# A change to a kernel

A Trainium2 kernel in raw Bass. Each change is traced through the code before it is run; then its result is given, and at the end why.

## The inputs

From the reference program:

~~~python
D_MODEL = 1024
BATCH = 1
SEQ = 128
DEPTH = 4
DEC_BATCH = 1
DEC_SEQ = 512
PAST_LEN = 128
GRID_W = 64
N_MIXERS = 4
HEAD_DIM = 64
N_HEADS = D_MODEL // HEAD_DIM
N_KV = N_HEADS // 4
GQA_GROUP = N_HEADS // N_KV
DIFF_HEADS = D_MODEL // (2 * HEAD_DIM)
POOL_WINDOWS = (2, 4, 8, 16)
POOL_GROUPS = len(POOL_WINDOWS)
POOL_CH = D_MODEL // POOL_GROUPS
WINDOW = 128
Q_BLOCK = 128
D_FF = ((8 * D_MODEL // 3 + 127) // 128) * 128
CONV_W = 3
ROPE_THETA = 10000.0
EPS = 1e-6
NEG = -1e30
N_POOL = (DEPTH + 3) // 4
N_GQA = (DEPTH + 2) // 4
N_DIFF = (DEPTH + 1) // 4
N_WIN = DEPTH // 4
kernel_name = "hybrid_dit_prefix_ctx_step"
F32 = jnp.float32
~~~

The reference program's inputs, by name, type and shape:

~~~text
x_prompt: float32 [1, 128, 1024]
x_sample: float32 [1, 512, 1024]
cache_gqa_k: float32 [1, 1, 128, 4, 64]
cache_gqa_v: float32 [1, 1, 128, 4, 64]
cache_diff_k: float32 [1, 1, 128, 8, 2, 64]
cache_diff_v: float32 [1, 1, 128, 8, 128]
cache_win_k: float32 [1, 1, 128, 4, 64]
cache_win_v: float32 [1, 1, 128, 4, 64]
c: float32 [1, 1024]
c_ctx: float32 [1024]
norm1_g: float32 [4, 1024]
norm2_g: float32 [4, 1024]
w_mod: float32 [4, 1024, 6144]
b_mod: float32 [4, 6144]
ffn_w_in: float32 [4, 1024, 5632]
ffn_conv_w: float32 [4, 3, 5632]
ffn_conv_b: float32 [4, 5632]
ffn_w_out: float32 [4, 2816, 1024]
pool_w: float32 [1, 4, 256, 256]
pool_scale: float32 [1, 1024]
gqa_w_qkv: float32 [1, 1024, 1536]
gqa_q_norm: float32 [1, 64]
gqa_k_norm: float32 [1, 64]
gqa_w_o: float32 [1, 1024, 1024]
diff_w_qkv: float32 [1, 1024, 3072]
diff_q_norm: float32 [1, 64]
diff_k_norm: float32 [1, 64]
diff_lambda_q1: float32 [1, 64]
diff_lambda_k1: float32 [1, 64]
diff_lambda_q2: float32 [1, 64]
diff_lambda_k2: float32 [1, 64]
diff_sub_norm: float32 [1, 128]
diff_w_o: float32 [1, 1024, 1024]
win_w_qkv: float32 [1, 1024, 1536]
win_q_norm: float32 [1, 64]
win_k_norm: float32 [1, 64]
win_sink: float32 [1, 16]
win_w_o: float32 [1, 1024, 1024]
~~~

## The kernel

This version passes the check below. Parts that the changes do not touch are left out, as marked.

~~~python
import math
from contextlib import ExitStack
import numpy as np
import concourse.bass as bass
from concourse import mybir
F32 = mybir.dt.float32
F32R = mybir.dt.float32r
ALU = mybir.AluOpType
ACT = mybir.ActivationFunctionType
AX_X = mybir.AxisListType.X
ds = bass.ds
P = 128
D_MODEL = 1024
SEQ = 128
DEC_SEQ = 512
PAST = 128
DEPTH = 4
# ... lines 18 to 21 left out
GROUP = HEADS // KV_HEADS
# ... lines 23 to 29 left out
KT = D_MODEL // P
NT = (SEQ + DEC_SEQ) // P
CTX0, LAT0 = 1, SEQ + 2
COLS = SEQ + DEC_SEQ + 4
HALF = COLS // 2
BANK = 512
UNITS = 8
UNIT = 512
# ... lines 38 to 48 left out
FFN_CHUNK = [FIRST_CHUNK[l] + MIX_CHUNKS[l] for l in range(DEPTH)]
# ... lines 50 to 60 left out
B_H = B_XT + 4 * KT * COLS
B_W = B_H + 2 * 4 * KT * COLS
B_WO = B_W + 3 * 4 * UNITS * UNIT
B_N = B_WO + 3 * 4 * 2 * D_MODEL
B_C = B_N + 4 * NT * 3 * D_MODEL
def tile_col(j):
    return CTX0 if j == 0 else LAT0 + (j - 1) * P
# ... lines 68 to 71 left out
        self.eng, self.sem, self.n, self.loop = eng, sem, 0, 0
# ... lines 73 to 79 left out
def program(nc, t):
    with ExitStack() as ctx:
# ... lines 82 to 84 left out
        def const(name, shape, dtype=F32):
            size = 4 * int(np.prod(shape[1:]))
            place[0] += -place[0] % 32
            place[0] += size
            return at(name, shape, dtype, place[0] - size)
        def sem(name):
            return ctx.enter_context(nc.semaphore(name))
# ... lines 92 to 96 left out
        h_hi = at("h_hi", [P, KT, COLS], F32R, B_H)
        h_lo = at("h_lo", [P, KT, COLS], F32R, B_H + 4 * KT * COLS)
        W = 4 * UNITS * UNIT
        w_stage = at("w_stage", [P, UNITS, UNIT], F32, B_W)
        w_hi = at("w_hi", [P, UNITS, UNIT], F32R, B_W + W)
        w_lo = at("w_lo", [P, UNITS, UNIT], F32R, B_W + 2 * W)
# ... lines 103 to 106 left out
        M = 4 * 2 * KT * 2 * P
        m_stage = [at(f"m_stage{i}", [P, 2, KT, 2 * P], F32, B_N + i * M) for i in range(2)]
        C = 4 * COLS + -4 * COLS % 32
        u_raw = [at(f"u_raw{i}", [P, COLS], F32, B_N + M + i * C) for i in range(2)]
# ... lines 111 to 113 left out
        B_NORM = B_N + M + 8 * C
        sq_sum = at("sq_sum", [P, COLS], F32, B_NORM)
        sq = [at(f"sq{i}", [P, COLS], F32, B_NORM + (1 + i) * C) for i in range(2)]
# ... lines 117 to 153 left out
        KQ_CACHE, KQ_KC, KQ_QC, KQ_Q = 4, 5, 6, 7
# ... lines 155 to 163 left out
        ident = const("ident_sb", [P, P])
        ident_r = const("ident_r", [P, P], F32R)
        mask_r = const("mask_r", [P, 2, P], F32R)
        vec = const("vec_sb", [P, V_ALL])
        row = const("row_sb", [P, R_ALL])
        ones2 = const("ones2", [P, 2])
        ones = const("ones", [P, P])
        sq_tok = const("sq_tok", [P, NT])
        minus_half = const("minus_half", [P, HEADS])
        cond = const("cond", [P, KT, 32])
        mod_sums = const("mod_sums", [P, 4, 2])
        mod = [const(f"mod{i}", [P, 48, 2]) for i in range(2)]
        mod_a = const("mod_a", [P, KT, 2])
        pool_gate = const("pool_gate", [P, KT, 2])
        ms = const("ms", [P, NT])
        rs = const("rs", [P, NT])
        qms = [const(f"qms{i}", [P, 8]) for i in range(2)]
        qrs = [const(f"qrs{i}", [P, 8]) for i in range(2)]
        k_cache_d = [const(f"k_cache_d{i}", [P, P]) for i in range(2)]
        sub_c = const("sub_c", [P, 1])
        msd = const("msd", [P, 10, 4])
        rsd = const("rsd", [P, 10, 4])
        nsink = const("nsink", [P, HEADS])
        top = [const(f"top{i}", [P, 4]) for i in range(3)]
        shift = [const(f"shift{i}", [P, 4]) for i in range(3)]
        total = [const(f"total{i}", [P, 4]) for i in range(3)]
        sink_e = [const(f"sink_e{i}", [P, 4]) for i in range(3)]
        norm = [const(f"norm{i}", [P, 4]) for i in range(3)]
        lam = const("lam", [P, 4])
        lam_tmp = const("lam_tmp", [P, DH])
        mark = const("mark", [P, 8])
        assert place[0] <= nc.sbuf_usable_end, (place[0], nc.sbuf_usable_end)
        psA = ctx.enter_context(nc.psum_tensor("psA", [P, 4, BANK], F32))
        psB = ctx.enter_context(nc.psum_tensor("psB", [P, 4, BANK], F32))
# ... lines 198 to 211 left out
        s_dve = sem("dve_steps")
# ... lines 213 to 217 left out
        s_wlo = sem("w_lo_ready")
        s_wused = sem("w_used")
# ... lines 220 to 223 left out
        s_mod = sem("mod_computed")
        s_modok = sem("mod_ready")
        s_sq = sem("squares_ready")
        s_sqsum = sem("squares_added")
# ... lines 228 to 234 stand in the diff
        s_h = sem("h_ready")
        s_u = sems("u_evacuated", DEPTH)
        s_conv = sems("conv_done", DEPTH)
        s_silu = sems("silu_done", DEPTH)
        s_gate = sems("gate_done", DEPTH)
        s_ghi = sems("g_hi_ready", DEPTH)
        s_g = sems("g_ready", DEPTH)
        s_o = sems("ffn_out_computed", DEPTH)
        s_oadd = sems("ffn_out_added", DEPTH)
        s_mx = {0: sem("pool_out_computed")}
        s_mxadd = sems("mix_out_added", DEPTH)
# ... lines 246 to 291 left out
        def wused_after(cg, units):
            return UNITS * cg + units
        OUT_LAT = psB[:, 3, :]
        ATT_DONE = {1: KT, 2: 10, 3: KT}
        NORMED = {0: []}
        for l in (1, 2, 3):
            heads = 4 * [8] if l == 2 else [8, 8, KV_HEADS]
            NORMED[l] = [(c, j, n) for c, n in enumerate(heads) for j in range(NT)]
# ... lines 300 to 305 left out
        UNIT_AT = {(("c", h) if j == 0 else (h, j)): u for u, (h, j) in enumerate(UNITS_G)}
        SLOTS = range(-1, len(UNITS_G) + 9)
        KEY_PREP, QCTX_PREP, QUERY_PREP, PV_CTX, PV_PARTS = {}, {}, {}, {}, {}
        for g in range(KV_HEADS):
            first = UNIT_AT[GROUP * g, 1]
            QCTX_PREP[first - 1] = g
            QUERY_PREP[first + 2] = 2 * g + 1
            PV_CTX[UNIT_AT["c", g] + 4] = g
            if g < KV_HEADS - 1:
                QUERY_PREP[first + 10] = 2 * g + 2
                KEY_PREP[first + 12], KEY_PREP[first + 14] = (g + 1, 0), (g + 1, 1)
        for d in range(KT):
            for i, kt in enumerate((CACHE_TILE, 1, 2, 3, 4)):
                PV_PARTS[UNIT_AT[2 * d + 1, NT - 1] + 4 + i] = (d, kt)
        def g_uses():
            order = [(("k", 0, 0), 0, "ad"), (("k", 0, 1), 1, "ad"), (("q", 0), 2, "ad")]
            taken = [key for key, _, _ in order]
# ... lines 323 to 474 left out
        def attention_pe(pe, l):
# ... lines 476 to 546 left out
            def cache_probs_t(u):
# ... lines 548 to 554 left out
                pe.transpose(g_bank("pc", h, j), probs[u % 3][:, cache:cache + P], ident[:, :]).then_inc(s_t[l], 1)
# ... lines 556 to 616 left out
        def attention_diff_pe(pe, l):
# ... lines 618 to 704 left out
            pe.transpose(d_bank("g")[:, 0:P], row[:, R_SUB:R_SUB + P], ident[:, :]).then_inc(s_t[l], 1)
# ... lines 706 to 718 left out
        def attention_act(act, own, l):
            kv = qkv[3]
            def take(dst, src, *key):
                g_filled(act, l, *key)
                act.activation(dst, src, ACT.Copy).then_inc(s_ta[l], 1)
# ... lines 724 to 753 left out
            def exp(u):
# ... lines 755 to 765 left out
                src, shape = g_scores(l, u)
# ... lines 767 to 784 left out
            def out_hi(d):
                act.wait_ge(s_pv[l], d + 1)
                act.activation(h_hi[:, d, LAT0:LAT0 + DEC_SEQ], OUT_LAT, ACT.Copy).then_inc(s_ohi[l], 1)
# ... lines 788 to 805 left out
        def attention_diff_act(act, own, l):
            def exp(u):
                h, j = UNITS_D[u]
                for m in range(2):
# ... lines 810 to 813 left out
                    if j:
                        src = psA[:, 2 * m:2 * m + 2, 0:(NT * P) // 2]
                        dst = probs_d[u % 3][m][:, :].rearrange("p (a n) -> p a n", a=2)
                    else:
                        src, dst = psA[:, 2 * m, 0:P], probs_d[u % 3][m][:, 0:P]
                    act.activation(dst, src, ACT.Exp, bias=shift[u % 3][:, m:m + 1], scale=SCALE,
                                   accum_out=total[u % 3][:, m:m + 1]).then_inc(s_e[l], 1)
            def take_probs(u):
# ... lines 822 to 827 left out
                act.activation(ptd[h % 2][:, 0:NT - 1, (j - 1) * P:j * P],
                               d_bank("p", h, j).rearrange("p (a n) -> p a n", n=P), ACT.Copy).then_inc(s_ta[l], 1)
            def squares(kind, i):
                if kind == "l":
# ... lines 832 to 834 left out
                    src = out_d[:, :]
                else:
# ... lines 837 to 839 left out
                    src = out_c[:, 4 * i:4 * i + 4, :].rearrange("p a n -> p (a n)")
                act.activation(out_sq[kind == "c"][:, :], src, ACT.Square).then_inc(s_osqa, 1)
            def out_hi(kind, i):
                d_taken(act, "bc", kind, i)
                if kind == "l":
                    dst, src = h_hi[:, i, LAT0:LAT0 + DEC_SEQ], out_y[:, :]
                else:
                    dst = h_hi[:, 4 * i:4 * i + 4, CTX0:CTX0 + SEQ]
                    src = out_y[:, :].rearrange("p (a n) -> p a n", n=P)
                act.activation(dst, src, ACT.Copy).then_inc(s_ohi[l], 1)
# ... lines 850 to 875 left out
        def pool_pe(pe, product, mod_raw, mod_raw_sum):
# ... lines 877 to 906 left out
            def mix(d, out, cols):
                g, n = d // 2, slice(d % 2 * P, (d % 2 + 1) * P)
                for k in range(2):
# ... lines 910 to 912 left out
                    if k == 0:
                        first = ins
                return first, ins
            def mix_lat(d):
                if d % 2 == 0:
                    pe.wait_ge(s_minlo, d + 2)
                    pe.wait_ge(s_wlo, 4 * (d // 4) + 4)
                pe.wait_ge(s_mxadd[0], max(1, d - 1)) if d >= 2 else pe.wait_ge(s_avc, 5)
                first, ins = mix(d, psB[:, 2 + d % 2, :], (LAT0, LAT0 + DEC_SEQ))
                if d % 4 == 2:
                    first.then_inc(s_wused, 2)
                if d % 4 == 3:
                    ins.then_inc(s_wused, 2)
# ... lines 926 to 995 left out
        def pool_act(act, own, split_w, square):
# ... lines 997 to 1001 left out
            def copy_ones(g):
                act.wait_ge(s_av, g + 1)
                act.activation(ones_avg[:, g, :], psB[:, 3 - g % 2, :], ACT.Copy).then_inc(s_avc, 1)
# ... lines 1005 to 1008 left out
            act.activation(ones_avg_ctx[:, :, :].rearrange("p a n -> p (a n)"), psB[:, 2, :], ACT.Copy).then_inc(s_avc, 1)
# ... lines 1010 to 1015 left out
            for half in range(2):
                u = slice(4 * half, 4 * half + 4)
                act.wait_ge(s_w[half], 16)
                act.activation(w_hi[:, u, 0:2 * P], w_stage[:, u, 0:2 * P], ACT.Copy).then_inc(s_whi, 4)
            for d in range(KT):
                if d % 4 == 0:
                    act.wait_ge(s_minx, d // 4 + 1)
                    act.activation(h_hi[:, d:d + 4, CTX0:CTX0 + SEQ], mixed_ctx[:, :, :], ACT.Copy).then_inc(s_minxhi, 1)
                act.wait_ge(s_min, d + 1)
                act.activation(h_hi[:, d, LAT0:LAT0 + DEC_SEQ], mixed_in[d % 2][:, :], ACT.Copy).then_inc(s_minhi, 1)
# ... lines 1026 to 1031 left out
        def pool_gpsimd(pool, own):
            for j in range(NT):
                pool.wait_ge(s_yms, j + 1)
                pool.tensor_tensor(rs[:, j:j + 1], ms[:, j:j + 1], minus_half[:, 0:1], ALU.pow).then_inc(s_yrs, 1)
# ... lines 1036 to 1051 left out
        def pool_dve(dve, own, lo_w, mod_raw_copy, mod_raw_bias):
# ... lines 1053 to 1084 left out
            def mean(j):
                dve.wait_ge(s_xsq, j + 1)
                dve.tensor_scalar(ms[:, j:j + 1], sq_tok[:, j:j + 1], 1.0 / D_MODEL, EPS, ALU.mult, ALU.add).then_inc(s_yms, 1)
# ... lines 1088 to 1112 left out
            def pool_w_lo(half):
                u = slice(4 * half, 4 * half + 4)
                dve.wait_ge(s_whi, 4 * half + 4)
                dve.tensor_tensor(w_hi[:, u, 2 * P:4 * P], w_stage[:, u, 0:2 * P], w_hi[:, u, 0:2 * P].bitcast(F32),
                                  ALU.subtract).then_inc(s_wlo, 4)
            def modulated(d):
# ... lines 1119 to 1123 left out
                dve.scalar_tensor_tensor(out=mixed_in[d % 2][:, :], in0=psA[:, d % 2, :], scalar=mod_a[:, d, 1:2],
                                         in1=shifted[d % 2][:, :], op0=ALU.mult, op1=ALU.add).then_inc(s_min, 1)
# ... lines 1126 to 1143 left out
            def low_ctx(half):
                dve.wait_ge(s_minxhi, half + 1)
                c = (slice(None), slice(4 * half, 4 * half + 4), slice(CTX0, CTX0 + SEQ))
                dve.tensor_tensor(h_lo[c], mixed_ctx[:, :, :], h_hi[c].bitcast(F32), ALU.subtract).then_inc(s_minxlo, 1)
# ... lines 1148 to 1154 left out
            def add_mixed(d):
                if d % 4 == 3:
                    dve.wait_ge(s_wused, d + 1)
# ... lines 1158 to 1160 left out
                dve.scalar_tensor_tensor(out=x, in0=psB[:, 2 + d % 2, :], scalar=pool_gate[:, d, 1:2], in1=x,
                                         op0=ALU.mult, op1=ALU.add).then_inc(s_mxadd[0], 1)
# ... lines 1163 to 1231 left out
        def qkv_dve(dve, own, lo_w, l):
# ... lines 1233 to 1252 left out
            def means(i):
# ... lines 1254 to 1258 left out
                dve.tensor_scalar(qms[i % 2][:, 0:n], qms[i % 2][:, 0:n], 1.0 / DH, EPS, ALU.mult,
                                  ALU.add).then_inc(s_qms[l], 1)
# ... lines 1261 to 1300 left out
            dve.tensor_copy(mark[:, l:l + 1], ones2[:, 0:1]).then_inc(s_qkv, 1)
        def lo_part(dve, out, src, hi):
            return dve.tensor_tensor(out, src, hi.bitcast(F32), ALU.subtract)
        def attention_dve(dve, own, l):
# ... lines 1305 to 1308 left out
            def take(dst, src, hi, *key):
                g_taken_act(dve, l, *key)
                lo_part(dve, dst, src, hi).then_inc(s_td[l], 1)
# ... lines 1312 to 1330 left out
            def maximum(u):
# ... lines 1332 to 1335 left out
                src, _ = g_scores(l, u)
# ... lines 1337 to 1416 left out
        def attention_diff_dve(dve, own, l):
# ... lines 1418 to 1431 left out
            def take(kind, h):
# ... lines 1433 to 1435 left out
                first, n = {"k0": (0, 4), "k1": (KQ_CACHE, 3), "q": (KQ_Q, 4)}[kind]
# ... lines 1437 to 1493 left out
            def out_lo(kind, i):
                dve.wait_ge(s_ohi[l], BC_ORDER[kind, i] + 1)
                if kind == "l":
                    c = (slice(None), i, slice(LAT0, LAT0 + DEC_SEQ))
                    src = out_y[:, :]
                else:
                    c = (slice(None), slice(4 * i, 4 * i + 4), slice(CTX0, CTX0 + SEQ))
                    src = out_y[:, :].rearrange("p (a n) -> p a n", n=P)
                lo_part(dve, h_lo[c], src, h_hi[c]).then_inc(s_att[l], 1)
# ... lines 1503 to 1525 left out
        def _(sp):
            def load_w(c, half, late=0):
                if isinstance(c, int) and c >= N_CHUNKS:
                    return
                if not isinstance(c, int) or c >= 1:
                    sp.wait_ge(s_wlo, UNITS * (c - 1) + UNITS // 2 * (half + 1))
# ... lines 1532 to 1544 left out
            sp.dma_start(ident[:, :], t["ident"]).then_inc(s_small, 16)
            sp.dma_start(inv_row[0:1, :, :].rearrange("p a n -> p (a n)"), t["inv_count"][0:1, :]).then_inc(s_count, 16)
            x_dram = t["xT"].rearrange("p (k n) -> p k n", n=COLS)
            for i, (a, b) in enumerate(((0, LAT0 + P), (LAT0 + P, COLS))):
# ... lines 1549 to 1551 left out
            for half in range(2):
                n = UNITS // 2
# ... lines 1554 to 1562 left out
            for l in range(DEPTH):
# ... lines 1564 to 1570 left out
                else:
# ... lines 1572 to 1590 left out
                    for i, name in enumerate(("k", "v")):
# ... lines 1592 to 1604 left out
                    if l < DEPTH - 1:
# ... lines 1606 to 1612 left out
                cf = FFN_CHUNK[l]
                def ffn_loads(it, last):
                    load_w(it + (cf + 2), 0)
# ... lines 1616 to 1618 left out
                    if l < DEPTH - 1:
                        sp.wait_ge(s_mraw, it * 2 + 2 * (MOD_PASSES * (l + 1) + 1))
                        load_m(it + (MOD_PASSES * (l + 1) + 1), 0)
                    load_w(it + (cf + 2), 1)
# ... lines 1623 to 1627 left out
            for d in range(KT):
                sp.wait_ge(s_oadd[DEPTH - 1], KT * (ITERS - 1) + d + 1)
                sp.dma_start(t["yT"][:, d * COLS:(d + 1) * COLS], xT[:, d, :]).then_inc(s_y, 16)
            sp.wait_ge(s_y, 16 * KT)
            sp.wait_ge(s_kv_out, 32 * (DEPTH - 1))
        @block.gpsimd
        def _(pool):
            pool.memset(cond[:, :, :], 0.0).then_inc(s_pool, 1)
            pool.memset(minus_half[:, :], -0.5).then_inc(s_pool, 1)
            pool.wait_ge(s_pool, 2)
# ... lines 1638 to 1647 stand in the diff
            for l in range(DEPTH):
                if l:
                    norm_pow(2 * l)
                else:
# ... lines 1652 to 1667 left out
                for s in SLOTS_D if l == 2 else ():
                    if 0 <= s < len(UNITS_D):
# ... lines 1670 to 1676 left out
                        pool.tensor_tensor(a, a, b, ALU.add).then_inc(s_p[l], 1)
# ... lines 1678 to 1683 left out
        def _(pe):
            def product(outs, w, x, first, last):
                for n, (wp, xp) in enumerate(((w[0], x[0]), (w[0], x[1]), (w[1], x[0]))):
                    for o, (a, b) in outs:
                        ins = pe.matmul(o, wp, xp[:, a:b], start=first and n == 0, stop=last and n == 2)
                return ins
            def halves(ps, slot):
                return [(ps[:, 2 * slot + i, 0:HALF], (i * HALF, (i + 1) * HALF)) for i in range(2)]
            def mod_half(pair, g, loads, outs):
                pe.wait_ge(s_m[pair][g], loads * 16)
                n = 2 * P // len(outs)
                for c, out in enumerate(outs):
# ... lines 1696 to 1700 left out
            def mod_sum(rows, outs):
                pe.wait_ge(s_mrows, rows)
                for i in range(4):
                    ins = pe.transpose(outs[i], mod_rows[:, i, :], ident[:, :])
                ins.then_inc(s_mod, 1)
            def mod_raw(i):
                if i >= 2:
                    pe.wait_ge(s_modok, i - 1)
                for g in range(2):
                    mod_half(i % 2, g, i // 2 + 1, [psB[:, 1 - i % 2, 2 * P * g:2 * P * (g + 1)]])
            def mod_raw_sum(i):
                mod_sum(i + 1, [psB[:, 1 - i % 2, c * P:(c + 1) * P] for c in range(4)])
            def mod_ffn(l, it, g):
                mod_half(0, g, it + (6 + MOD_PASSES * l + 1),
                         [psB[:, 2 * g + c, 3 * P:4 * P] for c in range(2)])
            def mod_ffn_sum(l, it):
                mod_sum(it * 2 + (MOD_PASSES * (2 * l + 1) + 2), [psB[:, c, 3 * P:] for c in range(4)])
            def mod_gap(l, it):
                for g in range(2):
                    mod_half(0, g, it + (6 + MOD_PASSES * l + 1),
# ... lines 1721 to 1746 stand in the diff
                        pe.wait_ge(s_wlo, UNITS * cg + 2 * (dt % 4) + k // 4 + 1)
                    u, c = 2 * (dt % 4) + k // 4, (k % 4) * P
                    ins = product(x[2], (w_hi[:, u, c:c + P], w_lo[:, u, c:c + P]),
                                  (x[0][:, k, :], x[1][:, k, :]), k == 0, k == KT - 1)
                    if k == 3:
                        ins.then_inc(s_wused, 1)
                ins.then_inc(s_wused, 1)
            for l in range(DEPTH):
                c0 = FIRST_CHUNK[l]
                if l:
                    norm_pe(2 * l, (l - 1, MOD_PASSES - 1))
                if l == 0:
# ... lines 1759 to 1775 stand in the diff
                        for j in range(NT):
                            i = c * NT + j
                            if i < 4:
                                continue
                            pe.wait_ge(s_qe[l], i - 3)
# ... lines 1781 to 1787 stand in the diff
                                ins.then_inc(s_qp[l], 1)
                            else:
                                ins.then_inc(s_wused, 1)
                    (attention_diff_pe if l == 2 else attention_pe)(pe, l)
                    pe.wait_ge(s_att[l], ATT_DONE[l])
                    for dt in range(KT):
                        if dt >= 2:
                            pe.wait_ge(s_mxadd[l], dt - 1)
                        proj_tiles(l, c0 + QKV_CHUNKS[l] + dt // 4, dt,
                                   (h_hi, h_lo, halves(psB, dt % 2)))
                norm_pe(2 * l + 1, (l, 0) if 1 <= l < DEPTH - 1 else None)
                cf = FFN_CHUNK[l]
                def u_tile(it, ft, first):
                    if not (first and ft < 2):
                        pe.wait_ge(s_u[l], it * 4 + (ft - 1))
                    proj_tiles(l, it + cf, ft, (h_hi, h_lo, halves(psA, ft % 2)))
# ... lines 1804 to 1824 stand in the diff
                    for d in range(KT):
                        if d == 0 and l < DEPTH - 1:
                            pe.wait_ge(s_modok, it + (MOD_PASSES * (l + 1) + 1))
                        if not (isinstance(it, int) and it == 0 and d < 2):
                            pe.wait_ge(s_oadd[l], it * KT + (d - 1))
                        if d >= KT - 2 and l < DEPTH - 1 and not last:
                            mod_ffn(l, it + 1, d % 2)
                        for f in range(2):
                            ins = product(halves(psB, d % 2),
# ... lines 1834 to 1836 left out
                def ffn_iter(it, first):
                    if first:
                        first_u_tiles()
                    else:
                        u_tile(it, 0, first)
                        u_tile(it, 1, first)
                    if not first:
                        out_pass(it - 1)
                    elif l == 0:
# ... lines 1846 to 1852 stand in the diff
                    if first and l == 0:
                        mod_ffn_sum(l, 0)
                ffn_iter(0, True)
                ffn_iter(1, False)
# ... lines 1857 to 1860 left out
        def _(act):
            own = Steps(act, s_act)
            def split_w(c, units, waits=None):
                for u in units:
                    if waits is not None:
                        act.wait_ge(s_wused, waits + u + 1)
                    act.wait_ge(s_w[u // 4], c * 16 + 16)
                    act.activation(w_hi[:, u, :], w_stage[:, u, :], ACT.Copy).then_inc(s_whi, 1)
            def square(n, d):
# ... lines 1870 to 1873 left out
                if second:
                    act.wait_ge(s_mxadd[l], d + 1)
                    if d == 0 and l:
                        act.wait_ge(s_kv_out, 32 * l)
# ... lines 1878 to 1884 stand in the diff
                l, second = n // 2, n % 2
                for d in range(0 if not second else KT - 1 if l else KT, KT):
                    square(n, d)
                b = MOD_SH2 if second else MOD_SH1
                for d in range(KT):
                    act.wait_ge(s_xs, KT * (n - 1) + d + 1)
                    for i, (c, w) in enumerate(((CTX0, SEQ), (LAT0, DEC_SEQ))):
                        ins = act.activation(h_hi[:, d, c:c + w], xs[d % 2][:, c:c + w], ACT.Identity,
# ... lines 1893 to 1895 left out
                    ins.then_inc(s_hhi, 1)
# ... lines 1897 to 1900 left out
            for l in range(DEPTH):
# ... lines 1902 to 1906 left out
                else:
                    nq = QKV_CHUNKS[l]
                    kv = qkv[nq]
                    normed = {(c, j): (i, n) for i, (c, j, n) in enumerate(NORMED[l])}
                    for c in range(nq):
                        for j in range(NT):
                            i = c * NT + j
                            if j == NT - 1 and c < nq - 1:
                                split_w(c0 + c + 1, range(UNITS), waits=UNITS * (c0 + c))
                            if j < NT - 1:
                                act.wait_ge(s_qp[l], c * (NT - 1) + j + 1)
                            else:
                                act.wait_ge(s_wused, UNITS * (c0 + c + 1))
                            ps = psA[:, i % 4, :]
# ... lines 1921 to 1925 left out
                            act.activation(kv[:, j, c * UNIT:(c + 1) * UNIT], ps, ACT.Copy).then_inc(s_qe[l], 1)
# ... lines 1927 to 1930 left out
                    split_w(cw, range(UNITS))
                    for dt in range(KT):
                        split_w(cw + dt // 4 + 1, (2 * (dt % 4), 2 * (dt % 4) + 1), waits=UNITS * (cw + dt // 4))
                        if dt:
                            square(2 * l + 1, dt - 1)
                norm_act(2 * l + 1)
                cf = FFN_CHUNK[l]
                def evac(it, ft, first):
# ... lines 1939 to 1946 stand in the diff
                        act.activation(w_hi[:, u, :], w_stage[:, u, :], ACT.Copy).then_inc(s_whi, 1)
                def silu(it, p):
                    act.wait_ge(s_conv[l], it * 4 + (2 * p + 1))
                    act.activation(conv[0][:, 1:COLS - 1], conv[0][:, 1:COLS - 1], ACT.Silu).then_inc(s_silu[l], 1)
                def ghi(it, p):
                    act.wait_ge(s_gate[l], it * 2 + (p + 1))
                    act.activation(g_hi[:, p, 1:COLS - 1], conv[1][:, 1:COLS - 1], ACT.Copy).then_inc(s_ghi[l], 1)
                def ffn_iter(it, first, last):
                    for p in range(2):
                        evac(it, 2 * p, first)
                        if not last:
                            split_next(it, 2 * p)
                        evac(it, 2 * p + 1, first)
# ... lines 1960 to 1962 left out
                        if p == 0:
                            if not first:
                                act.wait_ge(s_o[l], it * KT)
                            act.wait_ge(s_wo, it * 16 + 16 * (ITERS * l + 1))
                            for f in range(2):
                                act.activation(wo_hi[:, f, :], wo_stage[:, f, :], ACT.Copy).then_inc(s_wohi, 1)
# ... lines 1969 to 1973 left out
                ffn_iter(ITERS - 1, False, l == DEPTH - 1)
        @block.vector
        def _(dve):
            own = Steps(dve, s_dve)
            def lo_w(u, value):
                dve.wait_ge(s_whi, value)
                dve.tensor_tensor(w_lo[:, u, :], w_stage[:, u, :], w_hi[:, u, :].bitcast(F32),
                                  ALU.subtract).then_inc(s_wlo, 1)
            def mod_bias(l, m, parts, count):
                dve.wait_ge(s_mod, count)
                own(dve.tensor_reduce(mod_sums[:, :, :], parts, AX_X, ALU.add))
# ... lines 1985 to 1991 left out
                dve.tensor_tensor(o, mod_sums[:, :, :], b.unsqueeze(2).to_broadcast([P, 4, 2]), ALU.add).then_inc(s_modok, 1)
            def mod_parts(ps):
                return ps[:, :, 3 * P:].rearrange("p i (q j) -> p i j q", q=4)[:, :, 0:2, :]
            def mod_raw_copy(i):
# ... lines 1996 to 1998 left out
                dve.tensor_copy(mod_rows[:, :, :].rearrange("p a n -> p (a n)"), psB[:, 1 - i % 2, :]).then_inc(s_mrows, 1)
            def mod_raw_bias(i):
                mod_bias(0, FIRST_ORDER[i], psB[:, 1 - i % 2, :].rearrange("p (i q j) -> p i j q", i=4, q=4)[:, :, 0:2, :], i + 1)
            def mod_copy_ffn(l, it, g, ps=psB):
# ... lines 2003 to 2006 left out
            def norm_dve(n):
                l, second = n // 2, n % 2
                md = mod[l % 2]
                m = n - 1
# ... lines 2011 to 2019 stand in the diff
                v = l * V_LAYER + (V_N2 if second else V_N1)
                def scales(d):
                    own(dve.scalar_tensor_tensor(out=mod_a[:, d, :], in0=md[:, sc + d.start:sc + d.stop, :], scalar=1.0,
                                                 in1=vec[:, v + d.start:v + d.stop].unsqueeze(2)
                                                 .to_broadcast([P, d.stop - d.start, 2]), op0=ALU.add, op1=ALU.mult))
                dve.wait_ge(s_modok, MOD_PASSES - 2 if n == 1 else MOD_PASSES * (l + 1) - (not second))
                scales(slice(0, KT))
                dve.wait_ge(s_stat, n)
                dve.tensor_scalar(ms[:, :], psB[:, 0, 0:2 * NT].rearrange("p (j t) -> p j t", t=2)[:, :, 0],
                                  1.0 / D_MODEL, EPS, ALU.mult, ALU.add).then_inc(s_ms, 1)
                if gap is not None:
                    for g in range(2):
                        mod_copy_ffn(*gap, g, psA)
                    mod_bias(gap[0] + 1, gap[1], mod_parts(psA), gap[1] + MOD_PASSES * (gap[0] + 1) + 1)
                if n == 1:
                    mod_raw_copy(10)
# ... lines 2036 to 2038 left out
                parts = ((CTX0, SEQ, psB[:, 2, 0:P]), (LAT0, DEC_SEQ, psB[:, 3, :]))
                def scaled(d):
                    if d >= 2:
                        dve.wait_ge(s_h, KT * m + d - 1)
                    for i, (c, w, r) in enumerate(parts):
# ... lines 2044 to 2049 left out
                def lo(d):
                    dve.wait_ge(s_hhi, KT * m + d + 1)
                    for i, (c, w, _) in enumerate(parts):
                        ins = dve.scalar_tensor_tensor(out=h_lo[:, d, c:c + w], in0=xs[d % 2][:, c:c + w],
                                                       scalar=md[:, sh + d, i:i + 1],
                                                       in1=h_hi[:, d, c:c + w].bitcast(F32),
                                                       op0=ALU.add, op1=ALU.subtract)
# ... lines 2057 to 2071 left out
            def add_out(slot, d, gate, done):
                for c, w, i in ((CTX0, SEQ, 0), (LAT0, HALF - LAT0, 1), (HALF, LAT0 + DEC_SEQ - HALF, 1)):
                    bank = 2 * slot + (c >= HALF)
                    at_ = c % HALF
                    ins = dve.scalar_tensor_tensor(out=xT[:, d, c:c + w], in0=psB[:, bank, at_:at_ + w],
                                                   scalar=gate[:, d, i:i + 1], in1=xT[:, d, c:c + w],
                                                   op0=ALU.mult, op1=ALU.add)
                    if c < HALF:
                        own(ins)
                ins.then_inc(done, 1)
            own(dve.memset(ones2[:, :], 1.0))
            own(dve.memset(ones[:, :], 1.0))
            own(dve.memset(hits[:, :, :], 0.0))
            for b in (h_hi, h_lo):
                own(dve.memset(b[:, :, 0:1].bitcast(mybir.dt.uint32), 0))
                own(dve.memset(b[:, :, LAT0 - 1:LAT0].bitcast(mybir.dt.uint32), 0))
                dve.memset(b[:, :, COLS - 2:COLS].bitcast(mybir.dt.uint32), 0).then_inc(s_const, 1)
            own.wait()
            for l in range(DEPTH):
# ... lines 2091 to 2096 left out
                else:
# ... lines 2098 to 2100 left out
                    for u in range(UNITS):
                        lo_w(u, UNITS * cw + u + 1)
                    for dt in range(KT):
                        dve.wait_ge(s_wused, UNITS * (cw + dt // 4) + 2 * (dt % 4) + 2)
                        add_out(dt % 2, dt, md[:, MOD_G1:MOD_G1 + KT, :], s_mxadd[l])
                        for u in (2 * (dt % 4), 2 * (dt % 4) + 1):
                            lo_w(u, UNITS * (cw + dt // 4 + 1) + u + 1)
# ... lines 2108 to 2116 left out
                cf = FFN_CHUNK[l]
                def convolve(it, ft, between=(None, None)):
                    dve.wait_ge(s_u[l], it * 4 + (ft + 1))
                    u, o = u_raw[ft % 2], conv[ft % 2]
                    v = it * 16 + (l * V_LAYER + V_CONV + 4 * ft)
                    n = COLS - 2
                    own(dve.tensor_scalar(o[:, 1:1 + n], u[:, 1:1 + n], vcol(v + 1), vcol(v + 3), ALU.mult, ALU.add))
# ... lines 2124 to 2126 left out
                    own(dve.scalar_tensor_tensor(out=o[:, 1:1 + n], in0=u[:, 0:n], scalar=vcol(v),
                                                 in1=o[:, 1:1 + n], op0=ALU.mult, op1=ALU.add))
# ... lines 2129 to 2131 left out
                    dve.scalar_tensor_tensor(out=o[:, 1:1 + n], in0=u[:, 2:2 + n], scalar=vcol(v + 2),
                                             in1=o[:, 1:1 + n], op0=ALU.mult, op1=ALU.add).then_inc(s_conv[l], 1)
# ... lines 2134 to 2146 left out
                def lo_next(it, ft):
                    for u in (2 * ft, 2 * ft + 1):
                        lo_w(u, it * UNITS + (UNITS * (cf + 1) + u + 1))
                def ffn_iter(it, first, last):
# ... lines 2151 to 2153 left out
                    convolve(it, 1, (None, None) if first else (0, 1))
                    if not first:
                        out_add(it - 1, 2)
                    gate(it, 0)
                    if not first:
# ... lines 2159 to 2162 left out
                    if not first:
                        for d in range(5, KT):
                            out_add(it - 1, d)
                            if d >= KT - 2 and l < DEPTH - 1:
                                mod_copy_ffn(l, it, d % 2)
                    elif l == 0:
# ... lines 2169 to 2228 left out
    both = np.stack([x["c_ctx"], x["c"][0]])
# ... lines 2230 to 2262 left out
def kernel(**inputs):
# ... lines 2264 to 2270 left out
    outs = {"yT": (P, KT * COLS)}
# ... lines 2272 to 2286 left out
~~~

## The check

Each version is built for the chip and then run in the instruction-level simulator with its race detector on. The run must end, and the outputs must be finite and agree with the reference within bounds. A version can fail by a data race, a semaphore race, a deadlock, NaN or inf, wrong values, a read of memory that it has not written, or a refusal by the build. The simulator fills memory that was never written with NaN and refuses most reads of bytes that still belong to an earlier tile.

## Change 1, to the kernel above

~~~diff
--- before.py
+++ after.py
@@ -228,7 +228,6 @@
         s_stat = sem("norm_sums_ready")
         s_ms = sem("norm_means_ready")
         s_rs = sem("norm_rstd_ready")
-        s_sqall = sem("all_squares_added")
         s_bc = sem("rstd_broadcast")
         s_xs = sem("x_scaled")
         s_hhi = sem("h_hi_ready")
@@ -1638,10 +1637,10 @@
             pool_own = Steps(pool, s_pown)
             def norm_pow(n):
                 m = n - 1
-                for d in range(1, KT - 1):
+                for d in range(1, KT - 2):
                     pool.wait_ge(s_sq, KT * m + d + 1)
                     if d > 1:
-                        pool.wait_ge(s_sqsum, (KT - 2) * m + d - 1)
+                        pool.wait_ge(s_sqsum, (KT - 3) * m + d - 1)
                     pool.tensor_tensor(sq_sum[:, :], sq_sum[:, :], sq[d % 2][:, :], ALU.add).then_inc(s_sqsum, 1)
                 pool.wait_ge(s_ms, n)
                 pool.tensor_tensor(rs[:, :], ms[:, :], minus_half[:, 0:NT], ALU.pow).then_inc(s_rs, 1)
@@ -1721,26 +1720,38 @@
                              [psA[:, 2 * g + c, 3 * P:4 * P] for c in range(2)])
             def mod_gap_sum(l, it):
                 mod_sum(it * 2 + (MOD_PASSES * (2 * l + 1) + 2), [psA[:, c, 3 * P:] for c in range(4)])
+            def keep_on(count, out):
+                for _ in range(count):
+                    pe.matmul(out[:, 0:P], ident[:, :], ones[:, :], start=True, stop=True)
             def norm_pe(n, gap=None):
                 if gap is not None:
                     mod_gap(*gap)
+                elif n == 2 * DEPTH - 1:
+                    keep_on(10, psA[:, 0, :])
                 if n == 1:
                     pe.wait_ge(s_modok, MOD_PASSES - 2)
-                pe.wait_ge(s_sqall, n)
-                for j in range(NT):
-                    c = tile_col(j)
-                    ins = pe.matmul(psB[:, 0, 2 * j:2 * j + 2], sq_sum[:, c:c + P], ones2[:, :],
-                                    start=True, stop=True)
+                for i, x in enumerate((sq_sum, sq[0], sq[1])):
+                    if i == 0:
+                        pe.wait_ge(s_sqsum, (KT - 3) * n)
+                    pe.wait_ge(s_sq, KT * n - 2 + i)
+                    for j in range(NT):
+                        c = tile_col(j)
+                        ins = pe.matmul(psB[:, 0, 2 * j:2 * j + 2], x[:, c:c + P], ones2[:, :],
+                                        start=(i == 0), stop=(i == 2), skip_group_check=True)
                 ins.then_inc(s_stat, 1)
                 if gap is not None:
                     mod_gap_sum(*gap)
                 if n == 1:
                     mod_raw(10)
+                else:
+                    keep_on(3, psB[:, 1, :])
                 pe.wait_ge(s_rs, n)
                 for j in range(NT):
                     o = psB[:, 2, 0:P] if j == 0 else psB[:, 3, (j - 1) * P:j * P]
                     ins = pe.transpose(o, rs[:, j:j + 1].to_broadcast([P, P]), ident[:, :])
                 ins.then_inc(s_bc, 1)
+                if n > 1:
+                    keep_on(6, psB[:, 1, :])
             def proj_tiles(l, cg, dt, x):
                 for k in range(KT):
                     if k % 4 == 0:
@@ -1759,17 +1770,22 @@
                     pe.wait_ge(s_cond, 1)
                     pool_pe(pe, product, mod_raw, mod_raw_sum)
                 else:
-                    def qkv_step(i, k):
+                    def qkv_hi(i, k):
                         o, col = psA[:, i % 4, :], tile_col(i % NT)
-                        hh, hl = h_hi[:, k, col:col + P], h_lo[:, k, col:col + P]
-                        pe.matmul(o, hl, w_hi[:, k, :], start=(k == 0), stop=False)
-                        pe.matmul(o, hh, w_hi[:, k, :], start=False, stop=False)
-                        return pe.matmul(o, hh, w_lo[:, k, :], start=False, stop=(k == KT - 1))
+                        hh = h_hi[:, k, col:col + P]
+                        pe.matmul(o, hh, w_hi[:, k, :], start=(k == 0), stop=False)
+                        pe.matmul(o, hh, w_lo[:, k, :], start=False, stop=False)
+                    def qkv_lo(i, k):
+                        o, col = psA[:, i % 4, :], tile_col(i % NT)
+                        return pe.matmul(o, h_lo[:, k, col:col + P], w_hi[:, k, :], start=False, stop=(k == KT - 1))
                     for k in range(KT):
                         pe.wait_ge(s_wlo, UNITS * c0 + k + 1)
+                        pe.wait_ge(s_hhi, KT * (2 * l - 1) + k + 1)
+                        for i in range(4):
+                            qkv_hi(i, k)
                         pe.wait_ge(s_h, KT * (2 * l - 1) + k + 1)
                         for i in range(4):
-                            ins = qkv_step(i, k)
+                            ins = qkv_lo(i, k)
                             if k == KT - 1:
                                 ins.then_inc(s_qp[l], 1)
                     for c in range(QKV_CHUNKS[l]):
@@ -1781,7 +1797,8 @@
                             for k in range(KT):
                                 if j == 0:
                                     pe.wait_ge(s_wlo, UNITS * (c0 + c) + k + 1)
-                                ins = qkv_step(i, k)
+                                qkv_hi(i, k)
+                                ins = qkv_lo(i, k)
                                 if j == NT - 1 and k < KT - 1:
                                     ins.then_inc(s_wused, 1)
                             if j < NT - 1:
@@ -1804,21 +1821,27 @@
                 def first_u_tiles():
                     if l == 0:
                         mod_raw_sum(10)
+                    places = [halves(psA, 0), halves(psA, 1), halves(psB, 0)][:2 if l == 0 else 3]
                     for k in range(KT):
                         if k % 4 == 0:
-                            pe.wait_ge(s_wlo, UNITS * cf + k // 4 + 3)
+                            pe.wait_ge(s_wlo, UNITS * cf + k // 4 + 2 * len(places) - 1)
                         if l == 0 and k == 3:
                             mod_raw(11)
                         if l == 0 and k == 5:
                             mod_raw_sum(11)
+                        pe.wait_ge(s_hhi, KT * 2 * l + k + 1)
+                        for ft, outs in enumerate(places):
+                            u, c = 2 * ft + k // 4, (k % 4) * P
+                            for n, w in enumerate((w_hi, w_lo)):
+                                for o, (a, b) in outs:
+                                    pe.matmul(o, w[:, u, c:c + P], h_hi[:, k, a:b], start=(k == 0 and n == 0), stop=False)
                         pe.wait_ge(s_h, KT * 2 * l + k + 1)
-                        for ft in range(2):
+                        for ft, outs in enumerate(places):
                             u, c = 2 * ft + k // 4, (k % 4) * P
-                            ins = product(halves(psA, ft), (w_hi[:, u, c:c + P], w_lo[:, u, c:c + P]),
-                                          (h_hi[:, k, :], h_lo[:, k, :]), k == 0, k == KT - 1)
-                            if ft == 0 and k in (3, 7):
-                                ins.then_inc(s_wused, 1)
-                    ins.then_inc(s_wused, 2)
+                            for o, (a, b) in outs:
+                                ins = pe.matmul(o, w_hi[:, u, c:c + P], h_lo[:, k, a:b], start=False, stop=(k == KT - 1))
+                            if k == 3 and ft == 0 or k == 7:
+                                ins.then_inc(s_wused, 2 if ft else 1)
                 def out_pass(it, last=False):
                     pe.wait_ge(s_g[l], it * 2 + 2)
                     pe.wait_ge(s_wolo, it * 2 + (2 * ITERS * l + 2))
@@ -1846,7 +1869,8 @@
                         pe.wait_ge(s_modok, MOD_PASSES)
                         mod_ffn(l, 0, 0)
                         mod_ffn(l, 0, 1)
-                    u_tile(it, 2, first)
+                    if not first or l == 0:
+                        u_tile(it, 2, first)
                     if not first and l < DEPTH - 1:
                         mod_ffn_sum(l, it)
                     u_tile(it, 3, first)
@@ -1878,7 +1902,7 @@
                 else:
                     act.wait_ge(s_oadd[l - 1], KT * (ITERS - 1) + d + 1)
                 if d >= 3:
-                    act.wait_ge(s_sqsum, (KT - 2) * m + d - 2)
+                    act.wait_ge(s_sqsum, (KT - 3) * m + d - 2)
                 dst = sq_sum if d == 0 else sq[d % 2]
                 act.activation(dst[:, :], xT[:, d, :], ACT.Square).then_inc(s_sq, 1)
             def norm_act(n):
@@ -1939,8 +1963,9 @@
                     act.wait_ge(s_wused, it * UNITS + (UNITS * cf + 2 * ft + 2))
                     if not (first and ft < 2):
                         act.wait_ge(s_conv[l], it * 4 + (ft - 1))
-                    act.activation(u_raw[ft % 2][:, :].rearrange("p (a n) -> p a n", a=2),
-                                   psA[:, 2 * (ft % 2):2 * (ft % 2) + 2, 0:HALF], ACT.Copy).then_inc(s_u[l], 1)
+                    src = psB[:, 0:2, :] if first and l and ft == 2 else psA[:, 2 * (ft % 2):2 * (ft % 2) + 2, :]
+                    act.activation(u_raw[ft % 2][:, :].rearrange("p (a n) -> p a n", a=2), src[:, :, 0:HALF],
+                                   ACT.Copy).then_inc(s_u[l], 1)
                 def split_next(it, ft):
                     for u in (2 * ft, 2 * ft + 1):
                         act.wait_ge(s_w[u // 4], it * 16 + 16 * (cf + 2))
@@ -2011,9 +2036,6 @@
                 gap = None if n in (1, 2 * DEPTH - 1) else (l - 1, MOD_PASSES - 1) if not second else (l, 0)
                 if n == 1:
                     mod_raw_copy(9)
-                dve.wait_ge(s_sqsum, (KT - 2) * n)
-                dve.wait_ge(s_sq, KT * n)
-                dve.tensor_tensor(sq_sum[:, :], sq_sum[:, :], sq[(KT - 1) % 2][:, :], ALU.add).then_inc(s_sqall, 1)
                 if n == 1:
                     mod_raw_bias(9)
                 sc = MOD_SC2 if second else MOD_SC1
~~~

### Trace

1. Hunks in order.
 - `s_sqall` is removed.
 - `norm_pow` adds d = 1..5 instead of 1..6, and the stride of `s_sqsum` becomes KT - 3 = 5.
 - `keep_on` is new: spare matmuls into psA bank 0 or psB bank 1.
 - `norm_pe` now sums `sq_sum`, `sq[0]` and `sq[1]` on the PE into psB bank 0, columns 0..9, with `start=(i == 0)`.
 - `qkv_step` splits into `qkv_hi` and `qkv_lo`, with a wait on `s_hhi`.
 - `first_u_tiles` gets a third place, psB banks 0 and 1, for l > 0, and new `s_wused` increments.
 - `u_tile(it, 2, first)` is skipped on the first trip for l > 0.
 - ACT `square` uses stride 5, and `evac` reads psB for ft 2.
 - `norm_dve` loses two waits and the last add.

2. Squares, n = 1 (m = 0). ACT writes d = 0 to `sq_sum`, odd d to `sq[1]` and even d to `sq[0]`. For d = 3 it waits `s_sqsum` >= 1, the add of d = 1, which last read `sq[1]`. For d = 6 it waits 4, the add of d = 4. For d = 7 it waits 5, the add of d = 5. So d = 6 stays in `sq[0]` and d = 7 in `sq[1]`. For n = 2, d = 3 waits 5 + 1 = 6 and d = 7 waits 10. GpSimd posts five per norm, so the counts fit.

3. PE reads, n = 1. The waits are `s_sqsum` >= 5, then `s_sq` >= 6, 7, 8. `sq_sum` is final at `s_sqsum` = 5; `sq[0]` is written at `s_sq` = 7 and `sq[1]` at 8. For n = 7 the values are 35 and 54, 55, 56. Every read has its producer's increment.

4. Could the next norm's squares overwrite `sq` under a PE read? The matmuls complete in order and post `s_stat`. DVE waits `dve.wait_ge(s_stat, n)` and posts `s_ms`, and the broadcast follows `s_rs`. ACT passes `act.wait_ge(s_xs, KT * (n - 1) + d + 1)` before later squares. The part of `scaled` that reads the broadcast is partly left out, but DVE has waited for `s_stat` before it, so the PE reads are behind `s_xs`.

5. The removed DVE block carried waits on `s_sqsum` and `s_sq`. DVE's next dependent action is the read of psB bank 0, behind `s_stat`, and that increment follows PE's waits on both counts. The lost waits are covered.

6. The accumulation itself, n = 1. The loop is i outside, j inside, all into `psB[:, 0, 2 * j:2 * j + 2]`, one 2 KiB bank and all four quadrants, since M = 128. Do five groups open at once keep their sums?
 - i = 0, j = 0: start clears the bank's bits, writes columns 0..1 and sets their bits.
 - i = 0, j = 1: start again. The Trainium skill's PSUM page says `first_mm` clears the written bits over the whole bank for the quadrants written, data untouched. The bits of columns 0..1 are now clear; those of 2..3 are set.
 - i = 0, j = 4: after it only the bits of columns 8..9 are set.
 - i = 1, j = 0: no start, bit clear, so `sq[0]` overwrites the `sq_sum` product and sets the bit. The same happens for j = 1, 2, 3. For j = 4 the bit is set and it adds.
 - i = 2: all bits are set, so `sq[1]` adds everywhere.

7. Result: for j = 0..3 the bank holds the squares of d = 6 and 7 only; j = 4 holds all eight. DVE takes these with `1.0 / D_MODEL` into `ms`, GpSimd raises to -0.5, and `rs` is about twice too large on four of five token tiles. The values are positive and finite. `skip_group_check=True` asks that the group check be skipped, so that check has no evident reason to stop the version here. The old code had one matmul per j, start and stop both True, where cleared neighbour bits did no harm.

8. Does normalization cancel the factor? The rows go through `xs` into `h_hi`/`h_lo`, then the FFN with SiLU and the gate, and the result is added to `xT`. A factor near two on the FFN input is not removed. It reaches `yT`, beginning at n = 1.

9. `keep_on`. At n = 7 it writes psA bank 0. PE has passed `pe.wait_ge(s_att[l], ATT_DONE[l])`, after the attention results are taken; some attention reads are unprinted. For n > 1, `keep_on(3, psB[:, 1, :])` comes after the wait on `s_sq` 8n. Those squares follow `s_mxadd` or `s_oadd`, so the reads of bank 1 by `add_out` and its FFN counterpart are over. DVE then reads bank 0, 2 or 3, all other banks. Operands are F32 `ident` and `ones`, 128 columns, legal for PE.

10. `qkv_hi`/`qkv_lo`: i = 0..3 use psA banks 0..3, one group per bank, with start on the first `hh` matmul at k = 0 and stop on the low part at k = 7. For l = 1, `s_hhi` waits 8 + k + 1, matching norm 2 (base KT * 1 = 8). The low part waits `s_h` at the same base. The groups here never share a bank.

11. `first_u_tiles`, l = 1: the `s_wlo` waits are base + 5 and base + 6. Units 0, 2, 4 and then 1, 3, 5 are ready at those counts, since units come in order. Places use six separate banks, one group each, so no start clears another group.

12. `s_wused` there: +1 at k = 3, then +1, +2, +2 at k = 7, total 6. `evac` waits 2, 4, 6 for ft 0, 1, 2, and `u_tile` 3 brings 8. For l = 0 the total is 4 and `u_tile` 2 follows. No increment is missing.

13. psB banks 0 and 1 under the third place: the last reader of bank 0 is the `ms` read, before `s_rs`, which PE awaited. The next PE writer is `out_pass(0)`, behind `pe.wait_ge(s_g[l], it * 2 + 2)`, which needs both gates and thus the ft 2 evacuation. ACT's ft 2 source condition `first and l and ft == 2` matches the skipped `u_tile`.

14. Weighing: the waits and counts hold in the printed lines. The start flags in `norm_pe` drop the `sq_sum` part for token tiles 0..3 on every schedule, in every norm from n = 1. This should show as finite outputs that miss the bounds. The doubt left is whether the simulator clears the bits over the bank as the chip does.

Verdict before the run: it gives wrong values (chance of passing: 7 in 100).

### Result

The version failed with a data race.

~~~text
PsumBankConflict: PSUM bank conflict (core 0): PE WRITE(psB) and the earlier DVE READ(psB) both use PSUM bank 4, partitions 0-31, and nothing orders them: the earlier instruction is DVE instruction #752 and engine PE is only synchronized with DVE instructions through #750.
Prior Instruction I-17111 : DVE TensorScalarPtr out=[dt.float32@xT_49_set+3994:[[5152, 128], [1, 192]]] in=[dt.float32@psB_set+130:[[2048, 128], [1, 192]], dt.float32@mod0_145_set+93:[[96, 128], [1, 1]], dt.float32@xT_49_set+3994:[[5152, 128], [1, 192]]] op0=AluOpType.mult reverse0=False op1=AluOpType.add reverse1=False apply_transpose=False is_tensor_scalar_addr=False is_scalar_tensor_tensor=True is_tensor_tensor_scan=False negate_second_output=False  update:S[dve_steps]++1
Current Instruction I-3147 :  PE Matmult wait:S[squares_ready]>=14 out=[dt.float32@psB_set:[[2048, 128], [1, 2]]] in=[dt.float32@ones2_139_set:[[2, 128], [1, 2]], dt.float32@sq_sum_66_set+1:[[644, 128], [1, 128]]] start_tensor_calc=True stop_tensor_calc=False tile_size=(128, 128) tile_position=(0, 0) 
~~~

## Trying a fix

The PE write is the first matmul of `norm_pe(2)`: `KT * n - 2 + i` with i = 0 gives its wait of 14, which covers the squares of d = 0..5 only. The DVE read, #752, starts at `xT` offset 3994 = 6 * 644 + 130, so d = 6, and at `psB` column 130 of bank 0, the message's bank 4. PE knows DVE only through #750. The removed `s_sqall` ordered that read; the staged wait replaced it too early. Square 6 follows `s_oadd` or `s_mxadd` for d = 6, so 8n - 1 frees banks 0 and 1; d = 7 likely uses the other slot. Waiting there keeps the last stage. Step 6's start flags also need repair: only the bank's first matmul may start.

~~~diff
--- before.py
+++ after.py
@@ -1734,9 +1734,9 @@
                     if i == 0:
                         pe.wait_ge(s_sqsum, (KT - 3) * n)
-                    pe.wait_ge(s_sq, KT * n - 2 + i)
+                    pe.wait_ge(s_sq, KT * n - 1 + i // 2)
                     for j in range(NT):
                         c = tile_col(j)
                         ins = pe.matmul(psB[:, 0, 2 * j:2 * j + 2], x[:, c:c + P], ones2[:, :],
-                                        start=(i == 0), stop=(i == 2), skip_group_check=True)
+                                        start=(i == 0 and j == 0), stop=(i == 2), skip_group_check=True)
                 ins.then_inc(s_stat, 1)
                 if gap is not None:
~~~

At n = 2 the waits become 15, 15 and 16, so DVE has finished d = 6 before PE writes bank 0. The increments exist already, so no deadlock is added. One start clears the bits of the whole bank; the other first products overwrite and later ones add. The risks are a simulator that clears only the written columns, and hazards after norm 1 that the stop hid, mainly in left-out attention lines. Neither looks likely. Chance of passing: 81 in 100.

The patched version passed the check.

The run confirms that both edits together pass; neither was run alone, so the need for the start edit rests on step 6, and the patched version was not run on a chip. The first edit cures the ordering fault, giving up the `sq_sum` products' start before square 6; the last stage stays. That "8n - 1 frees banks 0 and 1" does not hold at n = 1: there `mod_raw_bias(9)` reads bank 0 in `norm_dve`, and PE's wait on `s_modok` orders that read. "Only the bank's first matmul may start" holds for this interleaved order: with j outside, each column group could start.

## Why change 1 failed

By the Trainium skill's PSUM page, two engines must not access one bank and quadrant together, even at disjoint columns. Before the change, at n = 2, DVE posted `s_sqall` behind its earlier reads of the bank. On a chip an overlap raises `PSUM_COLLISION` and reads go wrong. The context part of d = 6 reads columns 1..128 there; likely it too was unordered and could have read overwritten sums.

The trace in hindsight. The gap lies in steps 4 and 5. Step 4 asked who might overwrite `sq`, and step 5 closed the removed block with "The lost waits are covered", looking only at what DVE does next. Neither asked who still reads psB bank 0 when PE passes the weaker waits. Step 9 did ask this, but only of bank 1 behind the full 8n squares. `add_out` prints `bank = 2 * slot + (c >= HALF)`, which was enough to ask it of bank 0.

Step 14's "the waits and counts hold in the printed lines" is false. Step 6's fault stands by the PSUM page, and step 7's factor follows, but the failing run stopped at the conflict and showed no wrong values. The patched version removes that fault too, so the passing run does not show it by itself. The verdict rested on the start flags and left the search for a race unfinished.

To carry over. When a PE step is moved ahead of the last items of a pipeline, list the last access by another engine to each bank and quadrant that it writes, and check that the new waits come after it. When several column groups in one PSUM bank are accumulated in interleaved order, check that no later `start` clears the bits of an open group.
